# A change to a kernel

A Trainium2 kernel in Tile for eight cores. Each change is traced through the code before it is run; then its result is given, and at the end why.

## The inputs

From the reference program:

~~~python
D_MODEL = 1024
BATCH = 1
SEQ = 512
DEPTH = 2
HEAD_DIM = 64
N_SB_HEADS = 12
SB_WIDTH = N_SB_HEADS * HEAD_DIM
N_MEM_HEADS = 4
MEM_WIDTH = N_MEM_HEADS * HEAD_DIM
MEM_TOKENS = 256
MIX_WIDTH = SB_WIDTH + MEM_WIDTH
POOL_WINDOWS = (2, 4, 8, 16)
N_POOL_GROUPS = len(POOL_WINDOWS)
POOL_WIDTH = SB_WIDTH
POOL_GROUP = POOL_WIDTH // N_POOL_GROUPS
D_FF = -(-8 * D_MODEL // (3 * 256)) * 256
SB_BLOCK = 128
N_A_LAYERS = DEPTH // 2
N_B_LAYERS = DEPTH - N_A_LAYERS
EPS = 1e-6
kernel_name = "yoco_pool_stickbreak_hybrid"
_drawn_inputs = setup_float32
def setup_float32(seed: int = 0) -> dict:
    key = jax.random.key(0)
    ks = jax.random.split(key, 24)
    f32 = jnp.float32
    out_gain = (2.0 * DEPTH) ** -0.5
    def w(k, shape, fan_in, gain=1.0):
        return jax.random.normal(k, shape, f32) * (gain * fan_in ** -0.5)
    def g(k, shape):
        return 1.0 + 0.05 * jax.random.normal(k, shape, f32)
    na, nb = N_A_LAYERS, N_B_LAYERS
    return {
        "x": jax.random.normal(ks[0], (BATCH, SEQ, D_MODEL), f32),
        "mem": jax.random.normal(ks[1], (BATCH, MEM_TOKENS, D_MODEL), f32),
        "mem_norm": g(ks[2], (D_MODEL,)),
        "a_norm_mix": g(ks[3], (na, D_MODEL)),
        "a_w_in": w(ks[4], (na, D_MODEL, MIX_WIDTH), D_MODEL),
        "a_w_group": w(ks[5], (na, N_POOL_GROUPS, POOL_GROUP, POOL_GROUP), POOL_GROUP),
        "a_scale": g(ks[6], (na, POOL_WIDTH)),
        "a_w_mem_kv": w(ks[7], (na, D_MODEL, 2 * MEM_WIDTH), D_MODEL),
        "a_w_out": w(ks[8], (na, MIX_WIDTH, D_MODEL), MIX_WIDTH, out_gain),
        "a_norm_ffn": g(ks[9], (na, D_MODEL)),
        "a_w_gu": w(ks[10], (na, D_MODEL, 2 * D_FF), D_MODEL),
        "a_w_down": w(ks[11], (na, D_FF, D_MODEL), D_FF, out_gain),
        "kv_norm": g(ks[12], (D_MODEL,)),
        "w_kv": w(ks[13], (D_MODEL, 2 * SB_WIDTH), D_MODEL),
        "b_norm_mix": g(ks[14], (nb, D_MODEL)),
        "b_w_q": w(ks[15], (nb, D_MODEL, MIX_WIDTH), D_MODEL),
        "b_w_mem_kv": w(ks[16], (nb, D_MODEL, 2 * MEM_WIDTH), D_MODEL),
        "b_w_out": w(ks[17], (nb, MIX_WIDTH, D_MODEL), MIX_WIDTH, out_gain),
        "b_norm_ffn": g(ks[18], (nb, D_MODEL)),
        "b_w_gu": w(ks[19], (nb, D_MODEL, 2 * D_FF), D_MODEL),
        "b_w_down": w(ks[20], (nb, D_FF, D_MODEL), D_FF, out_gain),
        "final_norm": g(ks[21], (D_MODEL,)),
    }
def setup_float32(seed=0):
    import zlib
    import numpy as np
    out = dict(_drawn_inputs(seed))
    spreads = {}
    factors = {'mem_norm': 8.0,
     'a_norm_mix': 3.14,
     'a_scale': 2.838,
     'a_norm_ffn': 2.81,
     'kv_norm': 4.167,
     'b_norm_mix': 8.0,
     'b_norm_ffn': 3.206}
    for name, (base, spread) in spreads.items():
        noise = np.random.default_rng([zlib.crc32(name.encode()), seed]).standard_normal(out[name].shape)
        drawn = base * np.exp(spread * noise) if base else spread * noise
        out[name] = __import__('jax').numpy.asarray(drawn.astype(out[name].dtype))
    for name, factor in factors.items():
        out[name] = (out[name] * factor).astype(out[name].dtype)
    return out
def setup_inputs():
    return {k: jnp.asarray(v).astype(jnp.bfloat16) for k, v in setup_float32(0).items()}
~~~

## The kernel

This version passes the check below. Parts that the changes do not touch are left out, as marked.

~~~python
from contextlib import ExitStack
import numpy as np
import ml_dtypes
from concourse import mybir
import concourse.bass as bass
BF = mybir.dt.bfloat16
F32 = mybir.dt.float32
HF = mybir.dt.float16
ALU = mybir.AluOpType
ACT = mybir.ActivationFunctionType
AXL = mybir.AxisListType
ALL = [list(range(8))]
AX = ("core_a", "core_b", "hbm")
EPS = 1e-6
NEG = -30000.0
FT = (128, 128, 96)
def input_shard_spec():
    return {"a_w_down": (None, AX, None), "b_w_down": (None, AX, None)}
def _tables():
    bf = ml_dtypes.bfloat16
    common = np.zeros((128, 592), np.float32)
    i = np.arange(128)
# ... lines 23 to 49 left out
def kernel(tc, ins, outs):
# ... lines 51 to 55 left out
    V, S, PE, G = nc.vector, nc.scalar, nc.tensor, nc.gpsimd
    def after(dma, inst):
        if inst is not None:
            tc.add_manual_dep(
                dma.ins,
                inst.ins.name,
                mybir.DependencyInfo(mybir.DependencyClass.Sync, mybir.DependencyReason.DATA),
                reason="hold a load back",
            )
# ... lines 65 to 70 left out
    ):
# ... lines 72 to 76 left out
        com = wp.tile([128, 592], BF, name="com")
        ident, tri = com[:, 0:128], com[:, 128:256]
        nones, ones = com[:, 256:384], com[:, 384:512]
        selh, sel = com[:, 512:544], com[:, 544:592]
        vt = wp.tile([64, 128], BF, name="vt")
        V.memset(vt[:], 0.0)
        vecs = ["a_norm_ffn", "kv_norm", "b_norm_mix", "b_norm_ffn"]
        fgb = wp.tile([128, 16], BF, name="fgb")
        x = ins["x"][0]
        front = wp.tile([128, 8192], BF, name="front", tag="wq")
# ... lines 87 to 89 left out
        front2 = wp.tile([128, 8192], BF, name="front2", tag="wo")
# ... lines 91 to 94 left out
        wg = wp.tile([96, 2, 192], BF, name="wg")
        band = wp.tile([128, 400], BF, name="band")
        mask = wp.tile([128, 16], BF, name="mask")
# ... lines 98 to 109 left out
        for n, nm in enumerate(("mem_norm", "a_norm_mix")):
            ld2(out=fgb[:, 8 * n : 8 * n + 8], in_=row(nm).rearrange("(p k) -> p k", k=8))
        def load_mem_w(nm, o):
            src = pk(ins[f"{nm}_w_mem_kv"][0]).rearrange("p k (j n) -> p (k j) n", j=2)
            ld(out=wkvm[:, 4 * o : 4 * o + 8].rearrange("p k a n -> p (k a) n"), in_=src[:, :, bass.ds(grp * 64, 64)])
        def load_up(nm, parts):
            if nm not in gu:
                gu[nm] = wp.tile([128, 8, 2, 352], BF, name=f"gu{nm}")
            src = ins[f"{nm}_w_gu"][0].rearrange("(k p) (t n) -> p k t n", p=128, t=2)
            for t, k, n, deps in parts:
                dma = ld(out=gu[nm][:, k : k + n, t], in_=src[:, k : k + n, t, bass.ds(pid * 352, 352)])
                for inst in deps:
                    after(dma, inst)
# ... lines 123 to 135 left out
        for n, nm in enumerate(vecs):
# ... lines 137 to 142 left out
        def load_down(nm, dep):
            wd[nm] = wp.tile([128, 3, 1024], BF, name=f"wd{nm}")
            ds = ins[f"{nm}_w_down"][0]
            after(ld(out=wd[nm][:, 0:2, :], in_=ds[0:256, :].rearrange("(j p) n -> p j n", p=128)), dep)
            after(ld(out=wd[nm][0:96, 2, :], in_=ds[256:352, :]), dep)
        wkv = wp.tile([128, 8, 1536], BF, name="wkv")
        ld(out=wkv[:, 0, :], in_=ins["w_kv"][0:128, :])
        def load_rows(dst, src, k, n, dep=None):
            after(ld(out=dst[:, k : k + n, :], in_=kp(src)[:, k : k + n, :]), dep)
        ld(out=mask[:], in_=mask_d[bass.ds(pid, 1), :, :].rearrange("o p n -> (o p) n"))
        id16 = wp.tile([128, 128], HF, name="id16")
        G.tensor_copy(id16[:], ident)
        eps = wp.tile([128, 1], F32, name="eps")
        V.memset(eps[:], EPS)
        forty = wp.tile([128, 1], F32, name="forty")
        V.memset(forty[:], 40.0)
        fg = wp.tile([128, 16], F32, name="fg")
        V.tensor_copy(fg[:], fgb[:])
        bc = lambda a, shape: a.unsqueeze(len(a.shape)).to_broadcast(shape)
        stat = ap.tile([128, 5], F32, name="stat")
        rst = ap.tile([128, 5], F32, name="rst")
        xT = ap.tile([128, 8, 256], HF, name="xT", tag="drecv0")
        mT = ap.tile([128, 8, 256], HF, name="mT", tag="drecv1")
        hT = ap.tile([128, 8, 16], HF, name="hT")
        def rms_rows(src, rows, col):
            junk = tp.tile([128, 1024], BF, name="junk", bufs=1)
            S.activation(junk[0:rows], src, ACT.Square, accum_out=stat[0:rows, col : col + 1])
            rstd_rows(rows, col)
        def rstd_rows(rows, col):
            S.activation(rst[0:rows, col : col + 1], stat[0:rows, col : col + 1], ACT.Ln, bias=eps[0:rows], scale=1.0 / 1024)
            S.activation(rst[0:rows, col : col + 1], rst[0:rows, col : col + 1], ACT.Exp, scale=-0.5)
        def flip(src, rows):
            ps = pb.tile([128, 8, rows], BF, name="big")
            sv = src.rearrange("p (j k) -> p k j", k=8)
            for k in range(8):
                PE.transpose(ps[:, k, :], sv[:, k, :], ident[0:rows, 0:rows])
            return ps
# ... lines 180 to 182 left out
        def scaled(dst, ps, col, rows):
            V.tensor_tensor(dst, ps[:], bc(fg[:, col : col + 8], [128, 8, rows]), op=ALU.mult)
        zeros = front2[:, 4608:5120]
        V.memset(zeros, 0.0)
        def warm(n, cols=512, src=None):
            ps = pb.tile([128, 512], F32, name="big")
            src = com if src is None else src
            for _ in range(n):
                PE.matmul(ps[:, 0:cols], src[:, 0:128], src[:, 0:cols], start=True, stop=True)
# ... lines 192 to 198 left out
        kvs = ap.tile([128, 2, 128], HF, name="kvs")
        kTa = ap.tile([64, 256], HF, name="kTa")
        qT = ap.tile([64, 256], HF, name="qT")
        def mem_kv(dst, o, pool, nm, t):
            ps = pool.tile([128, 128], F32, name=nm)
            for k in range(8):
                PE.matmul(
                    ps[:], mT[:, k, 128 * t : 128 * t + 128], wkvm[:, 4 * o + k].rearrange("p a b -> p (a b)"),
                    start=k == 0, stop=k == 7,
                )
            S.activation(dst[:, t, :], ps[:], ACT.Copy, scale=rst[:, 2 + t : 3 + t])
        def project(src, rows, c0):
            ps = pb.tile([rows, 256], F32, name="big")
            for k in range(8):
                PE.matmul(ps[:, c0:256], src[:, k, :], win[:, k, c0:256], start=k == 0, stop=k == 7)
            return ps
        def projected(ps, rows, t, col, c0):
            u[t] = ap.tile([rows, 256], HF, name=f"u{t}")
            S.activation(u[t][:, c0:256], ps[:, c0:256], ACT.Copy, scale=rst[0:rows, col : col + 1])
        ps = project(xT[:, :, 0:128], 128, 0)
        junk = tp.tile([128, 1024], BF, name="junk2", bufs=1)
# ... lines 220 to 229 left out
        ps = project(xT[:, :, 128:256], 128, 0)
# ... lines 231 to 234 left out
        ps = psm.tile([64, 128], HF, name="sm")
# ... lines 236 to 238 left out
        ps = psm.tile([64, 128], HF, name="sm")
        PE.transpose(ps[:], u[1][:, 0:64], id16[:])
        V.tensor_copy(qT[:, 128:256], ps[:])
        ps = psm.tile([64, 256], HF, name="sm")
# ... lines 243 to 245 left out
        slab = ap.tile([128, 2, 256], HF, name="slab")
        prT = ap.tile([128, 2, 256], HF, name="prT")
        class Softmax:
            def __init__(self, ps, scale):
                self.ps, self.scale = ps, scale
                self.mx = tp.tile([128, 1], F32, name="mx")
                self.nb = tp.tile([128, 1], F32, name="nb")
                V.tensor_reduce(self.mx[:], ps, axis=AXL.X, op=ALU.max)
                V.tensor_scalar(self.nb[:], self.mx[:], -scale, None, op0=ALU.mult)
            def exp(self):
                self.sm = tp.tile([128, 1], F32, name="smx")
                self.e = tp.tile([128, 256], HF, name="esm")
                S.activation(self.e[:], self.ps, ACT.Exp, bias=self.nb[:], scale=self.scale, accum_out=self.sm[:])
            def div(self):
                rs = tp.tile([128, 1], F32, name="rsx")
                pn = tp.tile([128, 256], HF, name="pn")
                V.reciprocal(rs[:], self.sm[:])
                V.tensor_scalar(pn[:], self.e[:], rs[:], None, op0=ALU.mult)
                return pn
        soft = []
        for t in range(2):
            ps = pb.tile([128, 256], F32, name="big")
            PE.matmul(ps[:], qT[:, 128 * t : 128 * t + 128], kTa[:], start=True, stop=True)
            soft.append(Softmax(ps[:], 0.125))
        pT = ap.tile([96, 2, 256], HF, name="pooledT")
        soft[0].exp()
        for c in range(2):
            sl = slice(64 + 96 * c, 160 + 96 * c)
            ps = pb.tile([96, 256], F32, name="big")
# ... lines 275 to 282 left out
        vps = psm.tile([128, 64], BF, name="sm")
        PE.transpose(vps[:], vt[:], ident[0:64, 0:64])
        gains = wp.tile([128, 64], F32, name="gains")
        V.tensor_copy(gains[:], vps[:])
        gain = {n: gains[:, 8 * j : 8 * j + 8] for j, n in enumerate(vecs)}
        pns = [soft[t].div() for t in range(2)]
        for t, (d0, dn) in enumerate(((0, 128), (128, 64))):
            ps = pb.tile([dn, 256], F32, name="big")
# ... lines 291 to 293 left out
        for t in range(2):
            pt = psm.tile([128, 2, 128], HF, name="sm")
# ... lines 296 to 298 left out
        xsend = ap.tile([128, 2, 2, 512], HF, name="xsend", tag="dsend0")
        pss = [pb.tile([128, 512], F32, name="big") for _ in range(4)]
        def out_project(t, ns=range(4)):
            for n in ns:
                c, b = n // 2, n % 2
                PE.matmul(
                    pss[n][:], slab[:, t, 128 * b : 128 * b + 128], woa[:, t, 512 * c : 512 * c + 512], start=t == 0, stop=t == 1,
                )
        out_project(0, (0, 1))
        ps_mem = psm.tile([128, 256], F32, name="sm")
# ... lines 309 to 313 left out
        def evac_send(dst, ps, n):
            o = dst[:, n // 2, n % 2, :]
            if n % 2 == 0:
                return S.activation(o, ps, ACT.Copy)
            return V.tensor_copy(o, ps)
        last = []
        def exchange(out, n, sent, **how):
            cc = last[0]
            inc = cc.remote_dma_broadcast_einops(out, sent, remote_sem=cc.sems[n], **how)
            cc.wait_inc(cc.sems[n], inc, acquire=[out])
        def all_to_all(recv, send, stream):
            with tc.collective(replica_groups=ALL, shared_outs=[recv[:]], sems=2, stream=stream) as cc:
                incs = [
                    cc.remote_dma_broadcast_einops(
                        wide(recv, c), wide(send, c), remote_sem=cc.sems[c], rearrange="R (S p) f -> S (R p) f"
                    )
                    for c in range(2)
                ]
                for c in range(2):
                    cc.wait_inc(cc.sems[c], incs[c], acquire=[wide(recv, c)])
        for n in range(4):
            x_sent = evac_send(xsend, pss[n][:], n)
        all4 = lambda t: t.rearrange("p c b n -> p (c b n)")
        wide = lambda t, c: t[:, c].rearrange("p b n -> p (b n)")
        xrecv = ap.tile([128, 2, 2, 512], HF, name="xrecv")
        all_to_all(xrecv, xsend, "M")
        def split(xn, nm):
            hi = ap.tile([128, 256], BF, name=f"hi{nm}", tag=f"hi{nm[-1]}")
            lo = ap.tile([128, 256], HF, name=f"lo{nm}", tag=f"lo{nm[-1]}")
            xf = xn.rearrange("p a b -> p (a b)")
            V.tensor_copy(hi[:], xf)
            V.tensor_tensor(lo[:], xf, hi[:], op=ALU.subtract)
            return hi, lo
        class Norm:
            def __init__(self, s, ps_x, nm):
                self.s, self.nm, self.ps, self.xg = s, nm, ps_x, []
            def square(self):
                self.sq = tp.tile([128, 8, 32], BF, name="sq")
                S.activation(self.sq[:], self.ps[:], ACT.Square)
            def gained(self, g, raw):
                j = len(self.xg)
                if raw:
                    xg = tp.tile([128, 8, 32], HF, name=f"h{self.s}{j}{self.nm}", tag=f"h{self.s}{j}")
                else:
                    xg = tp.tile([128, 8, 32], F32, name=f"xg{j}{self.s}", bufs=1)
                marks[f"hk{self.s}"] = V.tensor_tensor(xg[:], self.ps[:], bc(gain[g], [128, 8, 32]), op=ALU.mult)
                self.xg.append(xg)
                return xg
            def keep(self):
                self.xn = tp.tile([128, 8, 32], F32, name=f"xn{self.s}", bufs=1)
                S.activation(self.xn[:], self.ps[:], ACT.Copy)
            def sums(self):
                self.pss = psm.tile([128, 32], F32, name="sm")
                for k in range(8):
                    PE.matmul(self.pss[:], ones, self.sq[:, k, :], start=k == 0, stop=k == 7)
            def rstd(self):
                self.r = tp.tile([128, 32], F32, name=f"r{self.s}")
                S.activation(self.r[:], self.pss[:], ACT.Ln, bias=eps[:], scale=1.0 / 1024)
                S.activation(self.r[:], self.r[:], ACT.Exp, scale=-0.5)
            def sums_rows(self):
                self.pss = psm.tile([32, 1], F32, name="sm")
                for k in range(8):
                    PE.matmul(self.pss[:], self.sq[:, k, :], ones[:, 0:1], start=k == 0, stop=k == 7)
            def rstd_rows(self):
                self.r = tp.tile([32, 1], F32, name=f"rr{self.s}")
                S.activation(self.r[:], self.pss[:], ACT.Ln, bias=eps[0:32], scale=1.0 / 1024)
                S.activation(self.r[:], self.r[:], ACT.Exp, scale=-0.5)
            def out(self):
                h = tp.tile([128, 8, 32], HF, name=f"h{self.s}0{self.nm}", tag=f"h{self.s}0")
                marks[f"h{self.nm}{self.s}"] = V.tensor_tensor(
                    h[:], self.xg[0][:], self.r.unsqueeze(1).to_broadcast([128, 8, 32]), op=ALU.mult
                )
                return h
            def parts(self):
                return split(self.xn, f"{self.nm}{self.s}")
        def proj(ps_out, w, kslice, rhs_of_k, first):
            for k in range(8):
                mm = PE.matmul(ps_out, w[:, k, kslice], rhs_of_k(k), start=first and k == 0, stop=k == 7, skip_group_check=True)
            return mm
        def gather_h(s, h, nm):
            dst = ap.tile([128, 8, 256], HF, name=f"hall{nm}{s}", tag=f"hall{s}")
            with tc.collective(replica_groups=ALL, shared_outs=[dst[:]], sems=1, stream=s) as cc:
                inc = cc.remote_dma_broadcast_einops(
                    dst[:], h.rearrange("p k t -> p (k t)"), remote_sem=cc.sems[0], repeat="R p f -> S p R f"
                )
                cc.wait_inc(cc.sems[0], inc, acquire=[dst[:]])
            return dst
        blocked = lambda a: a.rearrange("p (b r i) -> p r b i", b=2, i=16)
        owned = lambda a: a.rearrange("p (r b i) -> p r b i", b=2, i=16)
        def ffn_up(s, nm):
            actT = acts[s] = ap.tile([128, 3, 256], HF, name=f"actT{nm}{s}", tag=f"actT{s}")
            hv = hall[s].rearrange("p r (k t) -> p r k t", k=8)
            last = None
            for j, sz in enumerate(FT):
                ps = pb.tile([128, 2, 256], F32, name="big")
# ... lines 409 to 418 left out
                e = tp.tile([128, 256], F32, name=f"e{s}")
                g = tp.tile([128, 256], F32, name=f"g{s}", bufs=1)
# ... lines 421 to 426 left out
                gup = tp.tile([128, 256], F32, name=f"gup{s}")
# ... lines 428 to 432 left out
        def stage_u(s, nm="b"):
            actT = acts[s] = ap.tile([128, 3, 256], HF, name=f"actT{nm}{s}", tag=f"actT{s}")
            hv = hall[s].rearrange("p r (k t) -> p r k t", k=8)
            for j, sz in enumerate(FT):
                for t in range(2):
                    if j == 2:
                        ps = pb.tile([128, 256], F32, name="big")
                        gps[s, j, t] = ps[:]
                    elif t == 0:
                        ps = pb.tile([128, 2, 256], F32, name="big")
# ... lines 443 to 449 left out
        def stage_s(s, j):
            sz = FT[j]
            e = tp.tile([128, 256], F32, name=f"e{s}")
            g = tp.tile([128, 256], F32, name=f"g{s}", bufs=1)
# ... lines 454 to 459 left out
            gup = tp.tile([128, 256], F32, name=f"gup{s}")
# ... lines 461 to 464 left out
        def stage_d(s, nm="b"):
            for j in (0, 1, 2):
                sz = FT[j]
                for n in range(4):
                    c, b = n // 2, n % 2
                    if j == 0:
                        dps[s, n] = pb.tile([128, 512], F32, name="big")
# ... lines 472 to 477 left out
        def stage_dv(s, nm="b"):
            dsend = ap.tile([128, 2, 2, 512], HF, name=f"dsend{nm}{s}", tag=f"dsend{s}")
            if nm == "a":
                drecv[s] = ap.tile([128, 2, 2, 512], HF, name=f"drecv{nm}{s}", tag=f"drecv{s}")
            for n in range(4):
                marks[f"dsend{nm}{s}"] = evac_send(dsend, dps[s, n][:], n)
                a2a = "R (S p) f -> S (R p) f"
                if nm == "a" and n == 3:
                    all_to_all(drecv[s], dsend, s)
                elif nm == "b" and n % 2:
                    exchange(wide(drecv[s], n // 2), 2 * s + n // 2, wide(dsend, n // 2), rearrange=a2a)
                yield
        gps, dps = {}, {}
        def flat(t):
            return t.rearrange("p a b -> p (a b)")
        def fold(ps, recv, rows):
            for c in range(2):
                for b in range(2):
                    for k in range(4):
                        mm = PE.matmul(
                            ps[:, 4 * c + k, 16 * b : 16 * b + 16], recv[:, c, b, 128 * k : 128 * k + 128], rows,
                            start=False, stop=c == 1 and b == 1 and k == 3, skip_group_check=True,
                        )
            return mm
        marks, xres, hall, drecv, acts = {}, {}, {}, {}, {}
        def stage_a(s):
            ps = psm.tile([128, 8, 32], F32, name="sm")
# ... lines 505 to 526 left out
        for s in range(2):
            t_ = ap.tile([128, 6, 2, 2, 16], HF, name=f"qbd{s}")
            V.memset(t_[:], 0.0)
            qbd.append(t_)
            t_ = ap.tile([128, 2, 2, 32], HF, name=f"qmb{s}")
            V.memset(t_[:], 0.0)
            qmb.append(t_)
        kall, vall, oBs, norms = {}, {}, {}, {}
        def stage_c(s):
            ps = psm.tile([128, 8, 32], F32, name="sm")
            for n, t in enumerate(xres[s]):
                PE.matmul(flat(ps), id16[:] if n else ident, t[:], start=n == 0, stop=False, skip_group_check=True)
            marks[f"x2{s}"] = fold(ps, drecv[s], sel[:, 16:32])
            yield
            norms[f"B{s}"] = n = Norm(s, ps, "B")
            n.gained("kv_norm", True)
            yield
            n.square()
            yield
            n.sums()
            yield
            n.rstd()
            n.r3 = n.r.rearrange("p (b i) -> p b i", b=2).unsqueeze(1).to_broadcast([128, 6, 2, 16])
            yield
        def stage_k(s):
            n = norms[f"B{s}"]
            hk = n.xg[0]
            ps = psm.tile([128, 6, 32], F32, name="sm")
# ... lines 555 to 557 left out
            ks = ap.tile([128, 16, 2, 6], HF, name=f"ks{s}")
# ... lines 559 to 561 left out
            kall[s] = ap.tile([128, 8, 192], HF, name=f"kall{s}")
            with tc.collective(replica_groups=ALL, shared_outs=[kall[s][:]], sems=1, stream=s) as cc:
                inc = cc.remote_dma_broadcast_einops(
                    kall[s][:], ks.rearrange("p i b m -> p (i b m)"), remote_sem=cc.sems[0], repeat="R p f -> S p R f"
                )
                cc.wait_inc(cc.sems[0], inc, acquire=[kall[s][:]])
            yield
        def stage_cx(s):
            n = norms[f"B{s}"]
            n.gained("b_norm_mix", True)
            yield
            n.keep()
            yield
        def stage_parts(s, nm):
            xres[s] = norms[f"{nm}{s}"].parts()
            yield
        def stage_q(s):
            n = norms[f"B{s}"]
            hq = n.xg[1]
            ps = psm.tile([128, 6, 32], F32, name="sm")
# ... lines 582 to 591 left out
            ps = psm.tile([128, 2, 32], F32, name="sm")
            for m in range(6, 8):
                proj(ps[:, m - 6, :], wq, slice(128 * m, 128 * m + 128), lambda k: hq[:, k, :], True)
            yield
            for h in range(2):
                pp = slice(64 * h, 64 * h + 64)
                V.tensor_tensor(qmb[s][pp, :, h, :], ps[pp, :, :], n.r[pp].unsqueeze(1).to_broadcast([64, 2, 32]), op=ALU.mult)
            yield
        def stage_v(s):
            n = norms[f"B{s}"]
            hk = n.xg[0]
            ps = psm.tile([128, 6, 32], F32, name="sm")
            for m in range(6):
                proj(ps[:, m, :], wkv, slice(768 + 128 * m, 896 + 128 * m), lambda k: hk[:, k, :], True)
                if m == 2:
                    yield
            yield
            vT = tp.tile([128, 6, 32], HF, name=f"vT{s}")
            V.tensor_tensor(vT[:], ps[:], n.r.unsqueeze(1).to_broadcast([128, 6, 32]), op=ALU.mult)
            yield
            pv = psm.tile([32, 768], HF, name="sm")
            for m2 in range(6):
                PE.transpose(pv[:, 128 * m2 : 128 * m2 + 128], vT[:, m2, :], id16[:])
            yield
            vs = ap.tile([32, 768], HF, name=f"vs{s}")
            marks[f"vs{s}"] = V.tensor_copy(vs[:], pv[:])
            for b in range(2):
                vall[2 * s + b] = ap.tile([128, 768], HF, name=f"vall{2 * s + b}")
            with tc.collective(replica_groups=ALL, shared_outs=[vall[2 * s][:], vall[2 * s + 1][:]], sems=1, stream=s) as cc:
                inc = 0
                for b in range(2):
                    inc += cc.remote_dma_broadcast_einops(
                        vall[2 * s + b][:], vs[16 * b : 16 * b + 16, :], remote_sem=cc.sems[0], repeat="R p f -> S (R p) f"
                    )
                cc.wait_inc(cc.sems[0], inc, acquire=[vall[2 * s][:], vall[2 * s + 1][:]])
            yield
        def stage_m(s):
            oBs[s] = oB = ap.tile([128, 8, 32], HF, name=f"oB{s}")
            ps = psm.tile([128, 256], F32, name="sm")
            for pr in range(2):
                PE.matmul(
                    ps[64 * pr : 64 * pr + 64, :], qmb[s][:, pr].rearrange("p a b -> p (a b)"), kTB[:, pr, :], start=True, stop=True
                )
            yield
            sf = Softmax(ps[:], 0.125)
            yield
            sf.exp()
            yield
            pn = sf.div()
            yield
            pt = psm.tile([128, 2, 128], HF, name="sm")
            for j in range(2):
                PE.transpose(pt[:, j, :], pn[:, 128 * j : 128 * j + 128], id16[:])
            yield
            pmT = tp.tile([128, 2, 128], HF, name=f"pmT{s}")
            V.tensor_copy(pmT[:], pt[:])
            yield
            ps = psm.tile([128, 2, 64], F32, name="sm")
            for pr in range(2):
                for j in range(2):
                    PE.matmul(
                        ps[:, pr, :], vB[:, j, 2 * pr : 2 * pr + 2, :].rearrange("p a b -> p (a b)"), pmT[:, j, 64 * pr : 64 * pr + 64],
                        start=j == 0, stop=j == 1,
                    )
            yield
            for h in range(2):
                pp = slice(64 * h, 64 * h + 64)
                V.tensor_copy(oB[pp, 6:8, :], ps[pp, :, 32 * h : 32 * h + 32])
            yield
        f2 = lambda a: a.rearrange("p a b c -> p (a b c)")
        old = {"sp0": "junk", "sp1": "pooledT", "spb0": "prT", "spb1": "u0", "w0": "slab", "w1": "u1"}
        def room(s, kb, shape, dt, nm):
            if s == 0:
                pool = tp if nm == "sp" and kb == 0 else ap
                return pool.tile(shape, dt, name=f"{nm}{s}{kb}", tag=old[f"{nm}{kb}"], bufs=1)
            return tp.tile(shape, dt, name=f"{nm}{s}{kb}", bufs=1)
        zall, spall, spball, wall = ({}, {}), ({}, {}), ({}, {}), ({}, {})
        blocks = lambda s: list(reversed(range(2 * s + 2)))
        def stage_z(s, kb):
            nkb, zs, sps = 2 * s + 2, zall[s], spall[s]
            if True:
                b0 = 1 if kb == nkb - 1 else 0
                nb = 2 - b0
                z = pb.tile([128, 6, nb, 32], F32, name="big")
                kv4 = kall[kb // 2].rearrange("p r (i b m) -> p (r i) b m", m=6, b=2)
                for pr in range(6):
                    mm = PE.matmul(
                        z[:, pr].rearrange("p a b -> p (a b)"),
                        kv4[:, :, kb % 2, pr],
                        qbd[s][:, pr, b0:2].rearrange("p a b c -> p (a b c)"),
                        start=pr == 0, stop=True, skip_group_check=True,
                    )
                marks[f"z{s}{kb}"] = mm
                if kb >= 2 * s:
                    PE.matmul(
                        z[:, :, 0, :], ident, mexp.rearrange("p a b c -> p a (b c)"), start=False, stop=True, skip_group_check=True
                    )
                zs[kb] = z
                yield
                sp = room(s, kb, [128, 6, nb, 32], F32, "sp")
                S.activation(sp[:], z[:], ACT.Relu, bias=forty[:], scale=-1.0)
                S.activation(sp[:], sp[:], ACT.Exp, bias=forty[:], scale=-1.0)
                S.activation(sp[:], sp[:], ACT.Ln, bias=1.0)
                sps[kb] = sp
                yield
        def stage_x(s, kb):
            zs, sps, spbs = zall[s], spall[s], spball[s]
            if True:
                sp = sps[kb]
                spb = room(s, kb, list(zs[kb].shape), BF, "spb")
                V.tensor_tensor(sp[:], sp[:], zs[kb][:], op=ALU.max)
                yield
                V.tensor_copy(spb[:], sp[:])
                spbs[kb] = spb
                yield
# ... lines 707 to 723 left out
        def stage_P(s):
            order, nkb, ws = blocks(s), 2 * s + 2, wall[s]
            ops = psm.tile([128, 6, 2, 32], F32, name="sm")
# ... lines 727 to 748 left out
        def stage_e(s):
            ps = psm.tile([128, 8, 32], F32, name="sm")
# ... lines 751 to 765 left out
            if s == 1:
                yall = wp.tile([128, 2, 2, 1024], BF, name="yall", tag="wq")
                for q in range(2):
                    drecv[q] = ap.tile([128, 2, 2, 512], HF, name=f"drecvb{q}", tag=f"drecv{q}")
# ... lines 770 to 772 left out
                        tc.collective(replica_groups=ALL, shared_outs=[drecv[0][:], drecv[1][:], yall[:]], sems=9, stream="M")
# ... lines 774 to 776 left out
        def stage_ex(s):
            n = norms[f"C{s}"]
            n.gained("b_norm_ffn", False)
            yield
            n.keep()
            yield
        outp, ya = {}, {}
        stack = ExitStack()
        def stage_r(s):
            outp[s] = [pb.tile([32, 512], F32, name="big") for _ in range(2)]
            for c in range(2):
                for k in range(4):
                    for n, t in enumerate(xres[s]):
                        PE.matmul(
                            outp[s][c][:, 128 * k : 128 * k + 128], t.rearrange("p (k t) -> p k t", k=8)[:, 4 * c + k, :],
                            id16[:] if n else ident, start=k == 0 and n == 0, stop=False, skip_group_check=True,
                        )
                yield
        def stage_g(s):
            ps = outp[s]
            for c in range(2):
                for b in range(2):
                    PE.matmul(
                        ps[c][:], sel[:, 16 - 16 * b : 48 - 16 * b], drecv[s][:, c, b, :], start=False, stop=b == 1, skip_group_check=True
                    )
                yield
            ss = tp.tile([32, 2], F32, name=f"ss{s}", bufs=1)
            xg = tp.tile([32, 2, 512], HF, name=f"xo{s}", tag="junk2", bufs=1)
            for c in range(2):
                junk = tp.tile([128, 1024], BF, name="junk", bufs=1)
                S.activation(junk[0:32, 0:512], ps[c][:], ACT.Square, accum_out=ss[:, c : c + 1])
                yield
                if c == 0:
                    V.tensor_scalar(ss[:, 0:1], ss[:, 0:1], 1.0 / 1024, EPS, op0=ALU.mult, op1=ALU.add)
                V.tensor_tensor(xg[:, c], ps[c][:], fgain[:, 512 * c : 512 * c + 512], op=ALU.mult)
                yield
            r = tp.tile([32, 1], F32, name=f"ro{s}", bufs=1)
            S.activation(r[:], ss[:, 1:2], ACT.Ln, bias=ss[:, 0:1], scale=1.0 / 1024)
            S.activation(r[:], r[:], ACT.Exp, scale=-0.5)
            yield
            yo = ap.tile([32, 1024], BF, name=f"yo{s}", tag="yo")
            for c in range(2):
                V.tensor_scalar(yo[:, 512 * c : 512 * c + 512], xg[:, c], r[:], None, op0=ALU.mult)
            cc, inc = last[0], 0
            blocks = [(b, slice(0, 1024)) for b in range(2)]
            if s == 1:
                blocks = [(b, slice(512 * c, 512 * c + 512)) for c in range(2) for b in range(2)]
            for n, (b, cols) in enumerate(blocks):
                sem = cc.sems[5 + n if s else 4]
                got = cc.remote_dma_broadcast_einops(
                    ya[s][:, b, cols], yo[16 * b : 16 * b + 16, cols], remote_sem=sem, repeat="R p f -> S (R p) f"
                )
                inc += got
                if s == 1:
                    cc.wait_inc(sem, got, acquire=[ya[s][:, b, cols]])
            if s == 0:
                cc.wait_inc(cc.sems[4], inc, acquire=[ya[s]])
            for b, cols in blocks:
                kb = 2 * s + b
                ld(out=outs[0][0, 128 * kb : 128 * kb + 128, cols], in_=ya[s][:, b, cols])
            yield
        def chain(*gens):
            for g in gens:
                yield from g()
        runs = {}
        def go(seq):
            for nm in seq.split():
                if nm[0] == "w":
                    warm(int(nm[1:]))
                    continue
                if nm not in runs:
                    kind = nm.rstrip("0123456789")
                    st = [int(c) for c in nm[len(kind):]]
                    make = {
                        "a": stage_a, "c": stage_c, "cx": stage_cx, "q": stage_q, "v": stage_v, "m": stage_m, "z": stage_z,
                        "x": stage_x, "t": stage_t, "P": stage_P, "e": stage_e, "ex": stage_ex, "u": stage_u, "s": stage_s,
                        "d": stage_d, "k": stage_k, "ua": lambda s: stage_u(s, "a"), "sa": stage_s,
                        "da": lambda s: stage_d(s, "a"), "dva": lambda s: stage_dv(s, "a"), "dv": stage_dv, "g": stage_g, "r": stage_r,
                        "upa": lambda s: ffn_up(s, "a"),
                        "p": lambda s: stage_parts(s, "B"), "ep": lambda s: stage_parts(s, "C"),
                    }
                    runs[nm] = make[kind](*st)
                next(runs[nm])
        wq = wp.tile([128, 8, 1024], BF, name="wq", tag="wq")
        wob = wp.tile([128, 8, 1024], BF, name="wob", tag="wo")
# ... lines 862 to 868 left out
        mkvb = ap.tile([128, 1, 128], HF, name="mkvb")
# ... lines 870 to 873 left out
        mkv_all = ap.tile([128, 8, 128], HF, name="mkv_all")
        with tc.collective(replica_groups=ALL, shared_outs=[mkv_all[:]], sems=1, stream="M") as cc:
            inc = cc.remote_dma_broadcast_einops(
                mkv_all[:], mkvb.rearrange("p a b -> p (a b)"), remote_sem=cc.sems[0], repeat="R p f -> S p R f"
            )
            cc.wait_inc(cc.sems[0], inc, acquire=[mkv_all[:]])
        go("upa0 upa0")
        load_down("a", marks["hA1"])
        fgain = wp.tile([32, 1024], BF, name="fgain")
        after(ld(out=fgain[:], in_=row("final_norm")[0:1024].partition_broadcast(32)), marks["hA1"])
# ... lines 884 to 887 left out
        kTB = ap.tile([128, 2, 256], HF, name="kTB")
        kks = []
        mv = mkv_all.rearrange("p (g h) c -> p g h c", h=2)
        for pr in range(2):
            kk = tp.tile([128, 2, 2, 64], HF, name="kk")
            V.tensor_copy(kk.rearrange("p t g c -> p g t c"), mv[:, 2 * pr : 2 * pr + 2, :, 0:64])
            kks.append(kk)
        vB = ap.tile([128, 2, 4, 64], HF, name="vB")
        for t in range(2):
            V.tensor_copy(vB[:, t], mv[:, :, t, 64:128])
        mexp = ap.tile([128, 6, 2, 16], BF, name="mexp")
        V.tensor_copy(mexp.rearrange("p a b c -> p (a b) c"), mask.unsqueeze(1).to_broadcast([128, 12, 16]))
        go("upa0")
        ps = psm.tile([128, 2, 256], HF, name="sm")
# ... lines 902 to 904 left out
        V.tensor_copy(kTB[:], ps[:])
        go("upa0 ua1 upa0 da0 da0 da0 da0 da0 dva0 da0 dva0 da0 dva0 da0 dva0")
        for k in range(3, 8):
            load_rows(wq, ins["b_w_q"][0], k, 1, marks["dsenda0"])
        for k in range(3):
            load_rows(wob, ins["b_w_out"][0], k, 1, marks["dsenda0"])
        go("ua1 ua1 sa10 sa10 sa10 ua1 sa10 ua1 sa11 sa11 sa11 da1 sa12 ua1 sa12 sa11 c0 sa12 sa12 da1 c0 da1 cx0 da1 cx0 da1 p0 c0 da1 dva1 c0 dva1")
        go("da1 c0 da1 q0 dva1 dva1 k0 q0 q0 k0")
        for k in (3, 4):
            load_rows(wob, ins["b_w_out"][0], k, 1, marks["ks0"])
        go("v0 q0 c1 m0 v0 c1 m0 c1 z01 cx1 m0 z00")
        for k in (5, 6, 7):
            load_rows(wob, ins["b_w_out"][0], k, 1, marks["z00"])
        go("v0 k1 m0 z01 cx1 z00 x01 c1 p1 q1 c1 x01 x00 k1 t01 x00 m0 v0 q1 t00 t01 z10 m0 t01 v0 m0 v1 t00 z12 z10 m0 v1")
        go("t00 z11 x10 z12 z13 v1 P0 v1 P0 q1 x12 z13 v1")
        mid, late = [marks["ks1"], marks["vs0"]], [marks["vs1"]]
        load_up("b", [(t, k, 2, mid if t == 0 or k < 4 else late) for t in range(2) for k in (0, 2, 4, 6)])
        go("e0 x12 z11 x13 e0 q1 x13 x10 x11 t12 e0 m1 x11 t13 e0 ex0 t10 t12 e0 t13 t12 t11 e0")
        load_down("b", marks["hC0"])
        go("t13 t10 ex0 t10 t11 ep0 t11 m1 P1 m1 u0 P1 m1 u0 m1 u0 s00 m1 s00 s00 m1 u0 m1 s00 e1 s01 s01 s01 e1 u0 s01 e1")
        go("ex1 ex1 e1 d0 s02 e1 ep1 u0 s02 e1 d0 s02 d0 s02 d0 d0 d0 dv0 d0 dv0 d0 dv0 u1 dv0 u1 u1 s10 s10 s10 u1 s10 u1")
        go("s11 s11 s11 u1 s12 s12 s11 r0 s12 g0 r0 s12 g0 g0 g0 d1 g0 d1 g0 g0 d1 g0 d1 d1 d1 dv1 d1 dv1 d1 dv1 dv1 r1")
        go("r1 g1 g1 g1 g1 g1 g1 g1 g1")
        region.__exit__(None, None, None)
~~~

## The check

Each version is built for the chip and then run in the instruction-level simulator with its race detector on. The run must end, and the outputs must be finite and agree with the reference within bounds. A version can fail by a data race, a semaphore race, a deadlock, NaN or inf, wrong values, a read of memory that it has not written, or a refusal by the build. The simulator fills memory that was never written with NaN and refuses most reads of bytes that still belong to an earlier tile. Tile gives a tile its slot at its first write; tiles of one tag take their slots in the order in which the code first writes them, while other ready work may be reordered; a deadlock over slots is found when the kernel is built.

## Change 1, to the kernel above

~~~diff
--- before.py
+++ after.py
@@ -335,7 +335,7 @@
             x_sent = evac_send(xsend, pss[n][:], n)
         all4 = lambda t: t.rearrange("p c b n -> p (c b n)")
         wide = lambda t, c: t[:, c].rearrange("p b n -> p (b n)")
-        xrecv = ap.tile([128, 2, 2, 512], HF, name="xrecv")
+        xrecv = ap.tile([128, 2, 2, 512], HF, name="xrecv", tag="xrecv")
         all_to_all(xrecv, xsend, "M")
         def split(xn, nm):
             hi = ap.tile([128, 256], BF, name=f"hi{nm}", tag=f"hi{nm[-1]}")
@@ -352,24 +352,32 @@
                 S.activation(self.sq[:], self.ps[:], ACT.Square)
             def gained(self, g, raw):
                 j = len(self.xg)
-                if raw:
+                if raw and j == 0:
+                    xg = hkv[:, :, self.s, :]
+                elif raw:
                     xg = tp.tile([128, 8, 32], HF, name=f"h{self.s}{j}{self.nm}", tag=f"h{self.s}{j}")
                 else:
                     xg = tp.tile([128, 8, 32], F32, name=f"xg{j}{self.s}", bufs=1)
-                marks[f"hk{self.s}"] = V.tensor_tensor(xg[:], self.ps[:], bc(gain[g], [128, 8, 32]), op=ALU.mult)
+                marks[f"hk{self.s}"] = V.tensor_tensor(xg if raw and j == 0 else xg[:], self.ps[:], bc(gain[g], [128, 8, 32]), op=ALU.mult)
                 self.xg.append(xg)
                 return xg
             def keep(self):
                 self.xn = tp.tile([128, 8, 32], F32, name=f"xn{self.s}", bufs=1)
-                S.activation(self.xn[:], self.ps[:], ACT.Copy)
+                if self.nm == "A":
+                    V.tensor_copy(self.xn[:], self.ps[:])
+                else:
+                    S.activation(self.xn[:], self.ps[:], ACT.Copy)
             def sums(self):
                 self.pss = psm.tile([128, 32], F32, name="sm")
                 for k in range(8):
                     PE.matmul(self.pss[:], ones, self.sq[:, k, :], start=k == 0, stop=k == 7)
             def rstd(self):
-                self.r = tp.tile([128, 32], F32, name=f"r{self.s}")
-                S.activation(self.r[:], self.pss[:], ACT.Ln, bias=eps[:], scale=1.0 / 1024)
-                S.activation(self.r[:], self.r[:], ACT.Exp, scale=-0.5)
+                if self.nm == "B":
+                    self.r = rkv[:, self.s]
+                else:
+                    self.r = tp.tile([128, 32], F32, name=f"r{self.s}")[:]
+                S.activation(self.r, self.pss[:], ACT.Ln, bias=eps[:], scale=1.0 / 1024)
+                S.activation(self.r, self.r, ACT.Exp, scale=-0.5)
             def sums_rows(self):
                 self.pss = psm.tile([32, 1], F32, name="sm")
                 for k in range(8):
@@ -532,6 +540,8 @@
             V.memset(t_[:], 0.0)
             qmb.append(t_)
         kall, vall, oBs, norms = {}, {}, {}, {}
+        hkv = ap.tile([128, 8, 2, 32], HF, name="hkv")
+        rkv = ap.tile([128, 2, 32], F32, name="rkv")
         def stage_c(s):
             ps = psm.tile([128, 8, 32], F32, name="sm")
             for n, t in enumerate(xres[s]):
@@ -597,33 +607,32 @@
                 pp = slice(64 * h, 64 * h + 64)
                 V.tensor_tensor(qmb[s][pp, :, h, :], ps[pp, :, :], n.r[pp].unsqueeze(1).to_broadcast([64, 2, 32]), op=ALU.mult)
             yield
-        def stage_v(s):
-            n = norms[f"B{s}"]
-            hk = n.xg[0]
-            ps = psm.tile([128, 6, 32], F32, name="sm")
+        def stage_v():
+            ps = psm.tile([128, 6, 64], F32, name="sm")
             for m in range(6):
-                proj(ps[:, m, :], wkv, slice(768 + 128 * m, 896 + 128 * m), lambda k: hk[:, k, :], True)
+                proj(ps[:, m, :], wkv, slice(768 + 128 * m, 896 + 128 * m), lambda k: hkv[:, k].rearrange("p s t -> p (s t)"), True)
                 if m == 2:
                     yield
             yield
-            vT = tp.tile([128, 6, 32], HF, name=f"vT{s}")
-            V.tensor_tensor(vT[:], ps[:], n.r.unsqueeze(1).to_broadcast([128, 6, 32]), op=ALU.mult)
-            yield
-            pv = psm.tile([32, 768], HF, name="sm")
+            vT = tp.tile([128, 6, 64], HF, name="vT", bufs=1)
+            V.tensor_tensor(vT[:], ps[:], rkv.rearrange("p s t -> p (s t)").unsqueeze(1).to_broadcast([128, 6, 64]), op=ALU.mult)
+            yield
+            pv = psm.tile([64, 768], HF, name="sm")
             for m2 in range(6):
                 PE.transpose(pv[:, 128 * m2 : 128 * m2 + 128], vT[:, m2, :], id16[:])
             yield
-            vs = ap.tile([32, 768], HF, name=f"vs{s}")
-            marks[f"vs{s}"] = V.tensor_copy(vs[:], pv[:])
-            for b in range(2):
-                vall[2 * s + b] = ap.tile([128, 768], HF, name=f"vall{2 * s + b}")
-            with tc.collective(replica_groups=ALL, shared_outs=[vall[2 * s][:], vall[2 * s + 1][:]], sems=1, stream=s) as cc:
-                inc = 0
-                for b in range(2):
-                    inc += cc.remote_dma_broadcast_einops(
-                        vall[2 * s + b][:], vs[16 * b : 16 * b + 16, :], remote_sem=cc.sems[0], repeat="R p f -> S (R p) f"
-                    )
-                cc.wait_inc(cc.sems[0], inc, acquire=[vall[2 * s][:], vall[2 * s + 1][:]])
+            vs = ap.tile([64, 768], HF, name="vs")
+            marks["vs0"] = marks["vs1"] = V.tensor_copy(vs[:], pv[:])
+            for kb in range(4):
+                vall[kb] = ap.tile([128, 768], HF, name=f"vall{kb}")
+            with tc.collective(replica_groups=ALL, shared_outs=[vall[kb][:] for kb in range(4)], sems=2, stream="M") as cc:
+                for s in range(2):
+                    inc = 0
+                    for kb in (2 * s, 2 * s + 1):
+                        inc += cc.remote_dma_broadcast_einops(
+                            vall[kb][:], vs[16 * kb : 16 * kb + 16, :], remote_sem=cc.sems[s], repeat="R p f -> S (R p) f"
+                        )
+                    cc.wait_inc(cc.sems[s], inc, acquire=[vall[2 * s][:], vall[2 * s + 1][:]])
             yield
         def stage_m(s):
             oBs[s] = oB = ap.tile([128, 8, 32], HF, name=f"oB{s}")
@@ -689,8 +698,13 @@
                 zs[kb] = z
                 yield
                 sp = room(s, kb, [128, 6, nb, 32], F32, "sp")
-                S.activation(sp[:], z[:], ACT.Relu, bias=forty[:], scale=-1.0)
-                S.activation(sp[:], sp[:], ACT.Exp, bias=forty[:], scale=-1.0)
+                if (s, kb) in (((0, 0), (0, 1), )):
+                    S.activation(sp[:], z[:], ACT.Relu, bias=forty[:], scale=-1.0)
+                    S.activation(sp[:], sp[:], ACT.Exp, bias=forty[:], scale=-1.0)
+                else:
+                    V.tensor_scalar(sp[:], z[:], 40.0, None, op0=ALU.min)
+                    yield
+                    S.activation(sp[:], sp[:], ACT.Exp)
                 S.activation(sp[:], sp[:], ACT.Ln, bias=1.0)
                 sps[kb] = sp
                 yield
@@ -780,11 +794,17 @@
             yield
             n.keep()
             yield
-        outp, ya = {}, {}
+        outp, ya, xos = {}, {}, []
         stack = ExitStack()
         def stage_r(s):
-            outp[s] = [pb.tile([32, 512], F32, name="big") for _ in range(2)]
+            if s == 1:
+                outp[s] = [pb.tile([32, 512], F32, name="big") for _ in range(2)]
+            else:
+                res0 = ap.tile([32, 2, 512], F32, name="res0", tag="xrecv")
+                outp[s] = [psm.tile([32, 512], F32, name="sm")]
             for c in range(2):
+                if c == 1 and s == 0:
+                    outp[s].append(psm.tile([32, 512], F32, name="sm"))
                 for k in range(4):
                     for n, t in enumerate(xres[s]):
                         PE.matmul(
@@ -792,16 +812,34 @@
                             id16[:] if n else ident, start=k == 0 and n == 0, stop=False, skip_group_check=True,
                         )
                 yield
+            if s == 0:
+                for c in range(2):
+                    S.activation(res0[:, c], outp[s][c][:], ACT.Copy)
+                    if c == 1:
+                        outp[s] = res0
+                    yield
         def stage_g(s):
-            ps = outp[s]
+            if s == 1:
+                ps = outp[s]
+            else:
+                ps = [pb.tile([32, 512], F32, name="big") for _ in range(2)]
             for c in range(2):
                 for b in range(2):
                     PE.matmul(
-                        ps[c][:], sel[:, 16 - 16 * b : 48 - 16 * b], drecv[s][:, c, b, :], start=False, stop=b == 1, skip_group_check=True
+                        ps[c][:], sel[:, 16 - 16 * b : 48 - 16 * b], drecv[s][:, c, b, :],
+                        start=s == 0 and b == 0, stop=b == 1, skip_group_check=True,
                     )
                 yield
+            if s == 0:
+                xs = ap.tile([32, 2, 512], F32, name="xs0", tag="dsend0")
+                for c in range(2):
+                    V.tensor_tensor(xs[:, c], ps[c][:], outp[s][:, c], op=ALU.add)
+                    yield
+                ps = [xs[:, c] for c in range(2)]
             ss = tp.tile([32, 2], F32, name=f"ss{s}", bufs=1)
-            xg = tp.tile([32, 2, 512], HF, name=f"xo{s}", tag="junk2", bufs=1)
+            if not xos:
+                xos.append(wp.tile([128, 2, 2, 512], HF, name="xo", tag="wo"))
+            xg = xos[0][0:32, s]
             for c in range(2):
                 junk = tp.tile([128, 1024], BF, name="junk", bufs=1)
                 S.activation(junk[0:32, 0:512], ps[c][:], ACT.Square, accum_out=ss[:, c : c + 1])
@@ -908,21 +946,21 @@
             load_rows(wq, ins["b_w_q"][0], k, 1, marks["dsenda0"])
         for k in range(3):
             load_rows(wob, ins["b_w_out"][0], k, 1, marks["dsenda0"])
-        go("ua1 ua1 sa10 sa10 sa10 ua1 sa10 ua1 sa11 sa11 sa11 da1 sa12 ua1 sa12 sa11 c0 sa12 sa12 da1 c0 da1 cx0 da1 cx0 da1 p0 c0 da1 dva1 c0 dva1")
-        go("da1 c0 da1 q0 dva1 dva1 k0 q0 q0 k0")
+        go("ua1 ua1 sa10 sa10 sa10 ua1 sa10 c0 sa11 ua1 sa11 sa11 c0 cx0 k0 sa12 c0 cx0 sa11 sa12 p0 ua1 c0 sa12 da1 c0 sa12 da1 k0")
         for k in (3, 4):
             load_rows(wob, ins["b_w_out"][0], k, 1, marks["ks0"])
-        go("v0 q0 c1 m0 v0 c1 m0 c1 z01 cx1 m0 z00")
+        go("da1 q0 da1 q0 da1 da1 dva1 da1 dva1 da1 dva1 z00")
         for k in (5, 6, 7):
             load_rows(wob, ins["b_w_out"][0], k, 1, marks["z00"])
-        go("v0 k1 m0 z01 cx1 z00 x01 c1 p1 q1 c1 x01 x00 k1 t01 x00 m0 v0 q1 t00 t01 z10 m0 t01 v0 m0 v1 t00 z12 z10 m0 v1")
-        go("t00 z11 x10 z12 z13 v1 P0 v1 P0 q1 x12 z13 v1")
+        go("dva1 q0 z00 z01 q0 m0 m0 z01 x00 c1 x00 c1 m0 x01 v cx1 m0 c1 v cx1 x01 p1 c1 q1 c1 v t01 v q1 k1 t01 v")
+        go("t01 z10 k1")
         mid, late = [marks["ks1"], marks["vs0"]], [marks["vs1"]]
         load_up("b", [(t, k, 2, mid if t == 0 or k < 4 else late) for t in range(2) for k in (0, 2, 4, 6)])
-        go("e0 x12 z11 x13 e0 q1 x13 x10 x11 t12 e0 m1 x11 t13 e0 ex0 t10 t12 e0 t13 t12 t11 e0")
+        go("q1 z10 m0 t00 q1 z10 m0 z11 t00 m0 m1 z11 t00 x10 z11 P0 m0 z13 x10 z12 m1 P0 z13 m1 e0 z12 z13 m1 e0 x11 z12 x13")
+        go("x11 m1 x13 e0 x12 t13 e0 ex0 e0 x12 m1 ex0 t11 e0")
         load_down("b", marks["hC0"])
-        go("t13 t10 ex0 t10 t11 ep0 t11 m1 P1 m1 u0 P1 m1 u0 m1 u0 s00 m1 s00 s00 m1 u0 m1 s00 e1 s01 s01 s01 e1 u0 s01 e1")
-        go("ex1 ex1 e1 d0 s02 e1 ep1 u0 s02 e1 d0 s02 d0 s02 d0 d0 d0 dv0 d0 dv0 d0 dv0 u1 dv0 u1 u1 s10 s10 s10 u1 s10 u1")
-        go("s11 s11 s11 u1 s12 s12 s11 r0 s12 g0 r0 s12 g0 g0 g0 d1 g0 d1 g0 g0 d1 g0 d1 d1 d1 dv1 d1 dv1 d1 dv1 dv1 r1")
-        go("r1 g1 g1 g1 g1 g1 g1 g1 g1")
+        go("t13 t10 ep0 t13 t11 m1 t12 t10 t11 r0 m1 t10 t12 r0 r0 u0 t12 r0 P1 u0 P1 e1 s00 s00 s00 e1 u0 s00 e1 ex1 ex1 e1")
+        go("u0 e1 ep1 e1 u0 s01 s01 s01 u0 s02 s02 s01 d0 s02 u1 s02 u1 d0 s10 d0 s10 s10 d0 d0 d0 s10 dv0 d0 dv0 d0 dv0 u1")
+        go("dv0 u1 u1 s11 s11 s11 d1 s12 d1 s12 s11 u1 d1 s12 d1 s12 d1 d1 dv1 d1 dv1 d1 dv1 dv1 g0 g0 g0 r1 g0 g0 r1 g0")
+        go("g1 g0 g1 g0 g1 g0 g1 g1 g0 g1 g1 g1")
         region.__exit__(None, None, None)
~~~

### Trace

1. The diff, hunk by hunk.
- `xrecv` gets an explicit tag.
- `gained` sends raw `j == 0` to `hkv[:, :, s, :]`; `keep` uses V for "A"; `rstd` writes `rkv[:, s]` for "B", else a tile's `[:]`.
- New `hkv` [128,8,2,32] HF and `rkv` [128,2,32] F32.
- `stage_v` handles both halves: one PSUM tile [128,6,64], `pv` [64,768], `vs` [64,768], four `vall`, one collective on stream "M" with two sems.
- `stage_z` takes min/Exp with an extra yield, except for (0,0) and (0,1).
- `stage_r(0)` uses two "sm" tiles copied to `res0` (tag "xrecv"); `stage_g(0)` takes two "big" tiles and `xs0` (tag "dsend0"); `xo` moves to tag "wo".
- The `go` sequences are reordered.

2. Does the merged V projection read both halves after they are written? The c1 tokens run: fold, gained, square, sums, rstd. The sequence is `x00 c1 x00 c1 m0 x01 v`, so `hkv[:, :, 1, :]` is written by the second c1, before the first v. The third v multiplies by `rkv`; before it come `p1 c1 q1 c1 v`, and that last c1 is the fifth, which writes `rkv[:, 1]`. Half 0 is complete from c0. Five v tokens meet five yields.

3. Layout of the merged half. The column index is 32s + 16b + i, which is 16(2s+b) + i, so `vs[16 * kb : 16 * kb + 16, :]` is block kb = 2s+b. For kb = 0 the rows are 0..15, for 2 they are 32..47, for 3 they are 48..63. PSUM: 6·64·4 = 1536 B and 768·2 = 1536 B, each inside one 2 KiB bank. Each m group starts its own eight matmuls and finishes before the next starts; the Trainium skill (PSUM page) says a start clears only bits, so finished columns keep their data.

4. The collective. `sems=2` gives `cc.sems[0]` and `cc.sems[1]`; each receives two broadcasts, and its wait takes their summed `inc`, acquiring exactly those two tiles. No increment reaches the other half's semaphore. Half 1's sends are written after half 0's wait, but half 0's sends precede that wait on every core, so no cycle arises. "M" was closed after `mkv_all` and is reopened by e1, after the fifth v.

5. Do `stage_k` and `stage_q` still work? Their middles are left out. `hk` is now an access pattern that still takes `[:, k, :]`, and `n.r.rearrange`, `n.r[pp]` and `self.r.unsqueeze` apply to patterns. k0's first token follows the second c0, and its second token follows the fifth c0, as k1's two tokens did in the old order. z00 runs after two q0 tokens; the old order ran z10 after two q1 tokens. All four q0 come before m0.

6. Softplus. Old: Exp(40 − Relu(40 − z)) = Exp(min(z, 40)). New: `V.tensor_scalar(sp[:], z[:], 40.0, None, op0=ALU.min)`, then Exp and Ln with bias 1: the same value. A masked z near −30000 gives Exp → 0. The operand is a single PSUM input, which is legal for V. z10, z11, z12 and z13 each have three tokens, z00 and z01 two. Each x follows its last z: x10 after the third z10, x13 after the third z13, x12 after the third z12.

7. Token counts of the other stages: t1* three each, m0 and m1 eight, e0 and e1 six, P two, da1 eight, dva1 four. r0 has four yields and four tokens. g0 has 2+2+4+1+1 = 10 and ten tokens; g1 has eight and eight; r1 two and two. No generator runs out on the printed yields.

8. `stage_r(0)`. `ep0` precedes the first r0, so `xres[0]` is the C residual. Each matmul tile [32,512] F32 is one bank. The third call copies c = 0, the fourth copies c = 1 and sets `outp[0] = res0`, long before g0. `res0` is 4 KiB per partition, the size of `xrecv`, whose readers belong to stage_a. Could a late remote write land there? `cc.wait_inc(cc.sems[c], incs[c], acquire=[wide(recv, c)])` ends all writes to `xrecv` before its reads.

9. `stage_g(0)`. With `start=s == 0 and b == 0` both banks are overwritten, b = 1 accumulates, and the add then reads one PSUM and one SBUF operand, both from partition 0. `xs0` takes `dsend0` after `dsendb0`, which the remote sends read inside the still-open region. Is that reuse ordered? `yo` already follows this pattern, tag "yo" being rewritten by s = 1 after its sends in the same region; Tile tracks the DMA read of a source as an access before release.

10. `xo` on tag "wo": `wob` holds 16 KiB, `xo` 4 KiB. All e1 tokens precede g0. s = 0 and s = 1 write disjoint free ranges. `xs0` is complete before Square and the gain multiply, each in its own c order.

11. Slots of "sm" (the count is in left-out lines). At `v`, `c1`, `q1` the live tiles are the V projection, the sums and Q. The sums tile is freed by rstd, which needs neither V nor Q, so even two slots advance. During r0 the live ones are m1's output and the r0 tiles; m1's last token evacuates independently of r0.

12. Slots of "big". z10 to z13 make four, after t01 and with t00 ending in time. The tight place is `d1 s12 d1 s12 s11 u1`: up to four `dps` plus the j = 2 gate are live when u1's sixth tile is first written. Does the gate's release need the up tile? Those lines of `stage_s` are left out. The two s12 tokens before u1 can only use the gate, and the old order already put a d token before the sixth u. This remains a risk without a printed failure.

13. Step 12 touches names too: s12's second token precedes u1's sixth, so an up lookup there would fail. sa12 has the same order. The lines are left out, and no printed line shows that lookup.

14. Space: `hkv` 1024 B, `rkv` 256 B, a single `vT` and a single `vs` replace per-half tiles, and `xo` leaves "junk2"; growth is small or negative.

15. Weighing. Every new read has a writer before it, the sends and waits match, and the arithmetic is unchanged. The riskiest new access is the `xs0` write into `dsend0` inside the open region, closed by the release after the send's read; the remaining doubt is the "big" slot count. The forecast is a pass.

Verdict before the run: it passes the check (chance of passing: 77 in 100).

### Result

The version passed the check.

## Why change 1 passed

A near version deadlocked:

~~~text
concourse.bass_interp.DeadlockException: Deadlock detected!
Tile xo1_1939 (needed by I-1946, InstTensorTensor from kernel.py::847) is waiting for a slot of tag 'junk2' of pool 'tmp' (bufs=1); all of that tag's slots are held by xo0_1918.
If the tiles on a line above must be live at the same time, raise bufs= for their tag or give some of them another tag.
Core 0, ins I-1950, InstTensorScalarPtr from kernel.py::855 deadlocked waiting for instruction I-1946, InstTensorTensor from kernel.py::847 to start in instruction I-1950
[cut]
~~~

From that version to this one:

~~~diff
--- before.py
+++ after.py
@@ -795,5 +795,5 @@
             n.keep()
             yield
-        outp, ya = {}, {}
+        outp, ya, xos = {}, {}, []
         stack = ExitStack()
         def stage_r(s):
@@ -838,5 +838,7 @@
                 ps = [xs[:, c] for c in range(2)]
             ss = tp.tile([32, 2], F32, name=f"ss{s}", bufs=1)
-            xg = tp.tile([32, 2, 512], HF, name=f"xo{s}", tag="junk2", bufs=1)
+            if not xos:
+                xos.append(wp.tile([128, 2, 2, 512], HF, name="xo", tag="wo"))
+            xg = xos[0][0:32, s]
             for c in range(2):
                 junk = tp.tile([128, 1024], BF, name="junk", bufs=1)
~~~

The easiest place to break is the tail `g1 g0 g1 g0 g1 g0 g1 g1 g0 g1 g1 g1`. Six `g0` tokens come before it, so its four are the seventh to tenth. The fourth `g1` runs `V.tensor_tensor(xg[:, c], ...)`, the first write of half 1's gain product. The tenth `g0`, which reads half 0's product into `yo`, comes only after the fifth `g1`.

In the near version each half's `xg` was its own tile under `tag="junk2", bufs=1`. `xo1` therefore needed the tag's only slot, which `xo0` held, while `xo0`'s last reader stood behind it on V. The message names that cycle: I-1946, InstTensorTensor, needs `xo1`, the slot is held by `xo0`, and I-1950, InstTensorScalarPtr, waits for I-1946 to start.

`xos.append(wp.tile([128, 2, 2, 512], HF, name="xo", tag="wo"))` gives one tile for both halves, and `xg = xos[0][0:32, s]` takes disjoint parts, so half 1's write needs no release. The "wo" slot's earlier tile is `wob`; step 10's order puts every `e1` token before the first `g0`. The deciding rule, from the message and the text of the check, is that a tile gets its slot at its first write and one tag's tiles share its slots.

On a chip. No chip run of this version is shown, and a pass in the simulator leaves that open.

The trace in hindsight. The forecast was right, but no step tested the place that nearly broke. Step 10 found `xo` in "wo" written in disjoint ranges, without setting the interleaved `g0`/`g1` order against the old one-slot "junk2".

Step 11 is false in "the live tiles are the V projection, the sums and Q": at the first `v` the fold tile of `c1` is live too, since the third `c1` and the second `cx1` still read it. Step 4 argued from the place of the wait; here `cc.wait_inc` itself holds no engine, and half 1's sends touch no tile that half 0's wait acquires, so its order could not form a cycle. Step 12 is false in "u1's sixth tile": the printed lines of `stage_u` open one "big" tile each for j = 0 and j = 1 and two for j = 2, so the sixth `u1` token first writes the fourth tile.

Steps 5, 11, 12 and 13 rested on left-out lines; the pass settles the slot and name doubts of 11 to 13.

To carry over. When the stages of two halves are interleaved, check for each one-slot tag that the first half's last reader is issued before the second half's first write, or that both halves share one tile in disjoint parts.
